# A change to a kernel

A Trainium2 kernel in raw Bass. Each change is traced through the code before it is run; then its result is given, and at the end why.

## The inputs

From the reference program:

~~~python
D_MODEL = 1024
BATCH = 1
SEQ = 512
DEPTH = 4
N_MIXERS = 3
N_NSA = (DEPTH + 2) // 3
N_SGU = (DEPTH + 1) // 3
N_POOL = DEPTH // 3
RMS_EPS = 1e-6
LN_EPS = 1e-5
NEG_INF = -1e30
FORCE_SCORE = 1e9
NSA_HEADS = 16
NSA_KV_GROUPS = 4
NSA_HPG = NSA_HEADS // NSA_KV_GROUPS
NSA_HEAD_DIM = D_MODEL // NSA_HEADS
CMP_BLOCK = 32
CMP_STRIDE = 16
CMP_HIDDEN = 4 * NSA_HEAD_DIM
SEL_BLOCK = 64
SEL_TOPN = 16
WINDOW = 512
NSA_QBLOCK = 64
NSA_IN = NSA_HEADS * NSA_HEAD_DIM + 6 * NSA_KV_GROUPS * NSA_HEAD_DIM + 3 * NSA_HEADS
ROPE_THETA = 500000.0
ROPE_DIM = NSA_HEAD_DIM // 4
SGU_GROUPS = 8
SGU_WIDTH = D_MODEL
SGU_GROUP_DIM = SGU_WIDTH // SGU_GROUPS
SGU_CHUNK = 128
POOL_WINDOWS = (2, 4, 8, 16)
POOL_GROUPS = len(POOL_WINDOWS)
POOL_WIDTH = D_MODEL
POOL_GROUP_DIM = POOL_WIDTH // POOL_GROUPS
FFN_HIDDEN = -(-8 * D_MODEL // (3 * 256)) * 256
kernel_name = 'hybrid_nsa_gmlp_pool_swiglu_trunk'
~~~

The reference program's inputs, by name, type and shape:

~~~text
x: float32 [1, 512, 1024]
positions: int32 [1, 512]
mix_norm: float32 [4, 1024]
ffn_norm: float32 [4, 1024]
final_norm: float32 [1024]
nsa_w_in: float32 [2, 1024, 2608]
nsa_cmp_pos_k: float32 [2, 32, 64]
nsa_cmp_k_w1: float32 [2, 2048, 256]
nsa_cmp_k_w2: float32 [2, 256, 64]
nsa_cmp_pos_v: float32 [2, 32, 64]
nsa_cmp_v_w1: float32 [2, 2048, 256]
nsa_cmp_v_w2: float32 [2, 256, 64]
nsa_w_out: float32 [2, 1024, 1024]
sgu_w_in: float32 [1, 1024, 2048]
sgu_ln_g: float32 [1, 1024]
sgu_ln_b: float32 [1, 1024]
sgu_w_s: float32 [1, 8, 128, 128]
sgu_b_s: float32 [1, 8, 128]
sgu_w_out: float32 [1, 1024, 1024]
pool_w_in: float32 [1, 1024, 1024]
pool_w_grp: float32 [1, 4, 256, 256]
pool_scale: float32 [1, 1024]
pool_w_out: float32 [1, 1024, 1024]
ffn_w_gate_up: float32 [4, 1024, 5632]
ffn_w_down: float32 [4, 2816, 1024]
~~~

## The kernel

This version passes the check below. Parts that the changes do not touch are left out, as marked.

~~~python
from contextlib import ExitStack
import numpy as np
import concourse.bass as bass
from concourse import mybir
F32 = mybir.dt.float32
F32R = mybir.dt.float32r
BF16 = mybir.dt.bfloat16
I32 = mybir.dt.int32
ALU = mybir.AluOpType
ACT = mybir.ActivationFunctionType
AX = mybir.AxisListType
P = 128
S = 512
D = 1024
MT = D // P
TT = S // P
HEADS, GROUPS, DH = 16, 4, 64
NCMP = 32
# ... lines 19 to 21 left out
RING = 4
RAW = 2
AHEAD = RING - 1
KCW = S + 16
POOL_PAD = 16
RMS_EPS, LN_EPS, NEG = 1e-6, 1e-5, -1e30
# ... lines 28 to 31 left out
(VC, KC, KS, KWIN, MIXED, GATE, W2, V, NSA_OUT) = (0, 2, 4, 6, 8, 24, 25, 26, 30)
# ... lines 33 to 37 left out
KEY_DMAS = 32
# ... lines 39 to 55 left out
PAR_COLS = _at
GATES = 3 * HEADS
CON = {"ident": 0, "causal": P, "tril": P + S, "cmask": 2 * P + S, "halves": 2 * P + S + TT * P,
       "end": 2 * P + S + TT * P + GATES}
CON_COLS = CON["end"]
class Plan:
    def __init__(self, mixers):
        self.mixers = mixers
        self.mix, self.ffn, self.nsa = [], [], []
        b = a = 0
        for kind, _ in mixers:
# ... lines 67 to 81 left out
        return sum(1 for c in self.plain if c < self.ffn[l])
    def plain_use(self, b):
        return sum(1 for c in self.plain if c <= b and c % RING == b % RING)
    def out_block(self, l):
        kind = self.mixers[l][0]
        return self.mix[l] + {"nsa": NSA_OUT, "sgu": SGU_OUT, "pool": POOL_OUT}[kind]
# ... lines 88 to 90 left out
    def norm_blocks(self, n):
        return self.out_block(n // 2) if n % 2 else self.part_block(n // 2 - 1, 2)[1]
ITEMS = GROUPS * TT
# ... lines 94 to 100 stand in the diff
        n = HEADS_PER_PACK[t_of(i)]
        out += [(i, 0, 1)] + [(i, r, n) for r in range(1, 9, n)]
# ... lines 103 to 123 stand in the diff
        return [(br, r // 2 + j) for j in range(2) for br in range(2)]
    return [((r + k - 1) // 4, (r + k - 1) % 4) for k in range(n)]
# ... lines 126 to 135 stand in the diff
    plan = Plan(mixers)
    ctx = ExitStack()
    with ctx:
        home = {}
        def sb(name, shape, dt):
            t = ctx.enter_context(nc.sbuf_tensor(name, shape, dt))
            home[name] = nc.sbuf_base - 4 * int(np.prod(shape[1:]))
            return t
        def over(name, shape, base, at, dt=F32):
            return nc.alloc_sbuf_tensor_at(name, shape, dt, offset=home[base] + 4 * at)
        def sem(name):
            return ctx.enter_context(nc.semaphore(name))
        x = sb("x", [P, MT, S], F32)
        xs_hi = sb("xs_hi", [P, MT, S], F32R)
        xs_lo = sb("xs_lo", [P, MT, S], F32R)
# ... lines 151 to 155 left out
        mix_hi = sb("mix_hi", [P, MT, S], F32R)
        mix_lo = sb("mix_lo", [P, MT, S], F32R)
# ... lines 158 to 160 left out
        vstat = sb("vstat", [P, S], F32)
        work = sb("work", [P, 2, S], F32)
        work2 = sb("work2", [P, 2, S], F32)
        rope = sb("rope", [P, 2, S], F32)
        vbd_all = sb("vbd_all", [P, GROUPS, 4, VW], F32)
        vcf = sb("vcf", [P, DH], F32)
# ... lines 167 to 172 stand in the diff
        causal_b = sb("causal_b", [P, S], BF16)
# ... lines 174 to 180 stand in the diff
        ncols = sb("ncols", [P, 2, 2 * TT], F32)
        lstd = sb("lstd", [P, 4, TT], F32)
        attn = over("attn", [P, MT, S], "xs_lo", 0)
        branch = over("branch", [P, 4, 4 * DH], "xs_hi", 4 * S)
# ... lines 185 to 188 left out
        xg = over("xg", [P, MT, S], "xs_hi", 0)
        bank = [ctx.enter_context(nc.psum_tensor(f"bank{i}", [P, S], F32)) for i in range(4)]
        pair = ctx.enter_context(nc.psum_tensor("bank45", [P, 2, S], F32))
# ... lines 192 to 201 stand in the diff
        key_lo = hid_lo[:, :, :].rearrange("p (r g) t -> p r g t", r=2)
        stage_hi, stage_lo = mix_hi[:, 0:4, :], mix_hi[:, 4:8, :]
        kc2 = big[:, :].rearrange("p (v g t) -> p v g t", v=2, g=GROUPS)
        qf = big[:, 0:MT * S].rearrange("p (m t) -> p m t", m=MT)
# ... lines 206 to 212 left out
        con = big[:, 0:CON_COLS]
# ... lines 214 to 218 left out
        def f32(ap):
            return ap.bitcast(F32)
# ... lines 221 to 235 left out
        block_done = sem("block_done")
# ... lines 237 to 246 left out
        con_ready, ones_ready, rope_step, rope_sin = (sem(n) for n in (
            "con_ready", "ones_ready", "rope_step", "rope_sin"))
        tab_ready = sem("tab_ready")
        rot_a, rot_b, rotated = sem("rot_a"), sem("rot_b"), sem("rotated")
        kc_rows, stage_hi_ready, stage_lo_ready, key_full = (sem(n) for n in (
            "kc_rows", "stage_hi_ready", "stage_lo_ready", "key_full"))
        kc_pad = sem("kc_pad")
        cm_full, ch_full, ch_turned, ch_ready = (sem(n) for n in (
            "cm_full", "ch_full", "ch_turned", "ch_ready"))
        kcmp_hi, vcmp_full = sem("kcmp_hi"), sem("vcmp_full")
        vbd_zero, vbd_ready, val_ones, val_done = (sem(n) for n in (
            "vbd_zero", "vbd_ready", "val_ones", "val_done"))
        gate_turned, gate_ready, gate_masked = sem("gate_turned"), sem("gate_ready"), sem("gate_masked")
# ... lines 260 to 266 stand in the diff
        v_gelu, ln_step, ln_var, ln_std, vn_ready, row_sums = (sem(n) for n in (
            "v_gelu", "ln_step", "ln_var", "ln_std", "vn_ready", "row_sums"))
        ws_masked, bias_ready, u_gelu, mixed, sv_ready, mix_full, mix_hi_ready, mix_lo_ready = (
            sem(n) for n in ("ws_masked", "bias_ready", "u_gelu", "mixed", "sv_ready", "mix_full",
                             "mix_hi_ready", "mix_lo_ready"))
        pool_step, d_full, d_hi, d_lo, grp_done, y_hi, y_lo, z_pad = (sem(n) for n in (
            "pool_step", "d_full", "d_hi", "d_lo", "grp_done", "y_hi", "y_lo", "z_pad"))
        last_square, most_squares, xg_ready, x_turned, y_act, y_dve = (sem(n) for n in (
            "last_square", "most_squares", "xg_ready", "x_turned", "y_act", "y_dve"))
# ... lines 276 to 285 stand in the diff
        def rows_to(n):
            return sum(1 for k in rows if k <= n)
        def cols_to(n):
            return sum(1 for k in range(n + 1) if k not in rows)
        rows = [n for n in range(plan.norms - 1) if n % 2 or mixers[n // 2][0] == "sgu"]
# ... lines 291 to 294 left out
        def wait_past(eng, sem_, value):
            if not (type(value) is int and value <= 0):
                eng.wait_ge(sem_, value)
# ... lines 298 to 310 left out
        block = ctx.enter_context(nc.Block())
        @block.sync
        def _(sp):
# ... lines 314 to 350 left out
        def _(gp):
# ... lines 352 to 364 left out
            def nsa(l, a):
                for c in range(8):
                    v, k0 = c // 4, 4 * (c % 4)
                    gp.wait_ge(kc_rows, 16 * a + 8 * (v + 1))
                    rows = bass.AP(tensor=big, offset=v * GROUPS * KCW + 2 * k0,
                                   ap=[[2 * GROUPS * KCW, P], [2, 4], [KCW, GROUPS], [16, NCMP]])
                    at = PAR["pos"] + 32 * plan.mixers[l][1] + 16 * v + k0
                    bias = bass.AP(tensor=par, offset=at, ap=[[PAR_COLS, P], [1, 4], [0, GROUPS], [0, NCMP]])
                    nc.gpsimd.tensor_tensor(cm[:, v, bass.ts(c % 4, S)].rearrange("p (k g n) -> p k g n", k=4, g=GROUPS),
                                            rows, bias, ALU.add).then_inc(cm_full, 1)
# ... lines 375 to 384 stand in the diff
                        nc.gpsimd.tensor_copy(vbd_all[NCMP * j:NCMP * (j + 1), g, j, 0:DH],
                                              vcf[NCMP * g:NCMP * (g + 1), :]).then_inc(vbd_ready, 1)
            def columns(n):
                k = cols_of.index(n) + 1
                gp.wait_ge(row_ready, n + 1)
                gp.dma_start(rows_at[k:k + 1, :], rrow[0:1, :]).then_inc(row_saved, 16)
                gp.wait_ge(row_saved, 16 * k)
                gp.dma_start(rcol[:, :, 0], rows_at[k, :].rearrange("(t p) -> p t", p=P),
# ... lines 393 to 406 stand in the diff
                gp.memset(vbd_all[NCMP * j:NCMP * (j + 1), :, j, DH:VW], 1.0).then_inc(vbd_zero, 1)
            gp.wait_ge(vbd_zero, 5)
# ... lines 409 to 419 left out
        def _(act):
# ... lines 421 to 449 left out
            def row(n):
# ... lines 451 to 502 left out
            def nsa(l, a):
# ... lines 504 to 563 left out
                nc.scalar.activation(vcf[:, :], bank[(B + W2) % RING][:, P:P + DH], ACT.Copy).then_inc(vcmp_full, 1)
                act.wait_ge(key_full, 16 * KEY_DMAS * (a + 1))
                for j in range(4):
                    if j == 3:
                        act.wait_ge(gate_turned, a + 1)
                        for t in range(TT):
# ... lines 570 to 579 stand in the diff
                nc.scalar.activation(rope[:, 1, :], work2[:, 0, :], ACT.Sin, scale=col("sign", 0)).then_inc(rope_sin, 1)
                nc.scalar.activation(rope[:, 0, :], tmp[:, 2, :], ACT.Sin).then_inc(rope_sin, 1)
            def queries_high(a, i):
                g, t = i // TT, t_of(i)
                for h in range(2):
# ... lines 585 to 611 stand in the diff
                    nc.scalar.activation(mix_hi[:, 2 * g:2 * g + 2, bass.ts(t, P)],
# ... lines 613 to 623 stand in the diff
                        out_high(i)
            def sgu(l):
                B, n = plan.mix[l], norm_of_mixer(l)
                for half in range(2):
# ... lines 628 to 640 left out
                    for t in range(TT):
                        src = bank[4 + t] if half else bank[(B + t) % RING]
# ... lines 643 to 696 left out
            nc.scalar.activation(ident[:, :], con[:, CON["ident"]:CON["ident"] + P], ACT.Copy).then_inc(con_ready, 1)
            nc.scalar.activation(halves[:, :], con[:, CON["halves"]:CON["halves"] + GATES], ACT.Copy
                                 ).then_inc(con_ready, 1)
            nc.scalar.activation(tril[:, :], con[:, CON["tril"]:CON["tril"] + P], ACT.Copy).then_inc(con_ready, 1)
            nc.scalar.activation(ident_b[:, :], con[:, CON["ident"]:CON["ident"] + P], ACT.Copy
                                 ).then_inc(con_ready, 1)
            nc.scalar.activation(causal_b[:, :], con[:, CON["causal"]:CON["causal"] + S], ACT.Copy
# ... lines 704 to 709 stand in the diff
                    nsa(l, a)
                    a += 1
                elif kind == "sgu":
# ... lines 713 to 730 left out
        def _(dve):
# ... lines 732 to 896 left out
            def nsa(l, a):
# ... lines 898 to 969 left out
                nc.vector.tensor_tensor(kc[:, :, 1, :],
                                        bank[(B + W2) % RING][:, 0:P].rearrange("p (g n) -> p g n", g=GROUPS),
# ... lines 972 to 981 stand in the diff
                        dve.wait_ge(val_done, (TT - 1) * a + t + 1)
                    else:
                        dve.wait_ge(block_done, B + V + 4)
                    nc.vector.tensor_scalar(val[:, t, :, 0:DH],
                                            bank[4 + t][:, :].rearrange("p (b c) -> p b c", c=DH),
                                            rcol[:, t, 0:1], None, ALU.mult).then_inc(taken, 1)
                dve.wait_ge(gate_ready, 4 * (a + 1))
# ... lines 989 to 995 stand in the diff
                for h in range(2):
                    dve.wait_ge(q_hi_ready, 2 * (ITEMS * a + i) + h + 1)
                    nc.vector.scalar_tensor_tensor(
                        out=q_by_half[g][64 - 64 * h:128 - 64 * h, h, :, bass.ts(t, P)],
                        in0=qf[64 * h:64 * h + 64, 2 * g:2 * g + 2, bass.ts(t, P)], scalar=DH ** -0.5,
# ... lines 1001 to 1042 stand in the diff
                    dve.wait_ge(den_step, 4 * (i0 + i) + 2)
                    wait_past(dve, cs_added, i0 + i)
                    nc.vector.tensor_tensor(
                        branch[:, 0:2, :].rearrange("p c (j v) -> p c j v", v=DH), o[:, :, :, 0:DH],
                        d.unsqueeze(3).broadcast_to([P, 2, 4, DH]), ALU.mult).then_inc(cs_scaled, 1)
                def normalize_w(i):
# ... lines 1049 to 1055 stand in the diff
                    dve.wait_ge(den_step, 4 * (i0 + i) + 4)
                    wait_past(dve, osum_ready, i0 + i)
                    nc.vector.tensor_tensor(
                        branch[:, 2, :].rearrange("p (j v) -> p j v", v=DH), o[:, :, 0:DH],
                        d.unsqueeze(2).broadcast_to([P, 4, DH]), ALU.mult).then_inc(w_scaled, 1)
                def out_low(i):
                    g, t = i // TT, t_of(i)
                    tiles = (slice(None), slice(2 * g, 2 * g + 2), bass.ts(t, P))
                    dve.wait_ge(o_hi_ready, i0 + i + 1)
# ... lines 1065 to 1083 stand in the diff
                        out_low(i)
            def sgu(l):
# ... lines 1086 to 1254 left out
        def _(pe):
            def mm(out_, w, v, start, stop):
                return nc.tensor.matmul(out_, w, v, start=start, stop=stop)
# ... lines 1258 to 1375 left out
            def nsa(l, a):
# ... lines 1377 to 1383 left out
                def rows(k):
                    if k == 2:
                        norm_row(n)
# ... lines 1387 to 1392 left out
                for j in range(MIXED):
                    first = B + j == 0
# ... lines 1395 to 1439 left out
                last.then_inc(block_done, 1)
                def turn_gates():
                    pe.wait_ge(taken, B + V)
                    for t in range(TT):
# ... lines 1444 to 1468 stand in the diff
                            mm(dst[:, bass.ts(j, 2 * NCMP)], q_home[g][:, j, bass.ts(t, P)],
                               kc[:, g, :, :].rearrange("p c n -> p (c n)"), j == 0, False)
                        last = mm(dst[:, 0:2 * P].rearrange("p (j c n) -> p j c n", j=4, c=2)[:, :, 0, :], ident_b[:, :],
# ... lines 1472 to 1516 stand in the diff
                    wait_past(pe, o_lo_ready, i0 + i)
# ... lines 1518 to 1554 stand in the diff
                    out_part(2, 0, 2)
                    pe.wait_ge(o_lo_ready, i0 + ITEMS)
# ... lines 1557 to 1563 stand in the diff
                pe.wait_ge(var_ready, n + 1)
# ... lines 1565 to 1596 left out
            def pool(l):
                B = plan.mix[l]
                n0 = norm_of_mixer(l)
# ... lines 1600 to 1607 left out
                for n in range(MT):
                    m, dst = grouped(l, n)
# ... lines 1610 to 1639 left out
            def turn(k):
                h, t = turned[k]
                pe.wait_ge(xg_ready, 4 * (h + 1))
                if turned_in[k] < RING:
                    pe.wait_ge(taken, plan.blocks - (s_end - turned_in[k]) % RING)
                if turned_in[k] == 5:
                    pe.wait_ge(most_squares, 1)
                if turned_in[k] == 6:
                    pe.wait_ge(var_ready, n + 1)
                for m in range(4):
                    last = nc.tensor.transpose(bank[turned_in[k]][:, bass.ts(m, P)], xg[:, 4 * h + m, bass.ts(t, P)],
                                               ident[:, :])
                last.then_inc(x_turned, 1)
# ... lines 1653 to 1670 left out
    for l, (kind, j) in enumerate(mixers):
# ... lines 1672 to 1696 left out
        both = np.stack([gate, lin], axis=1)
# ... lines 1698 to 1733 left out
    con = np.zeros((P, CON_COLS), np.float32)
# ... lines 1735 to 1748 left out
    plan = Plan(mixers)
# ... lines 1750 to 1765 left out
~~~

## The check

Each version is built for the chip and then run in the instruction-level simulator with its race detector on. The run must end, and the outputs must be finite and agree with the reference within bounds. A version can fail by a data race, a semaphore race, a deadlock, NaN or inf, wrong values, a read of memory that it has not written, or a refusal by the build. The simulator fills memory that was never written with NaN and refuses most reads of bytes that still belong to an earlier tile. The race detector takes semaphore waits and drains, with what follows from them, as order. Queue order serves between TensorE's matmuls and transposes, except in the row-tile case below; on another engine it does not order a compute instruction's write after an earlier compute instruction's read, whatever the distance. It also counts as data races, when nothing orders them, two engines on one PSUM bank and 32-partition quadrant, reads included; two matmuls from different row tiles of one tiling mode into one bank and quadrant; and two Pool instructions in which different Q7 cores both read or both write the same 16 partitions, the cores being counted from each operand's start partition. A wait on an engine's compute instruction covers its earlier compute instructions. Most reads of SBUF or PSUM bytes last written under another tensor's name are refused, padding included.

## Change 1, to the kernel above

~~~diff
--- before.py
+++ after.py
@@ -94,7 +94,7 @@
 HEADS_PER_PACK = (4, 2, 1, 1)
 VW = DH + 1
 def t_of(i):
-    return TT - 1 - i % TT
+    return i if i < TT else TT - 1 - i % TT
 def packs_of_layer():
     out = []
     for i in range(ITEMS):
@@ -103,21 +103,38 @@
     return out
 PACKS = packs_of_layer()
 NPACKS = len(PACKS)
-FIRST = [next(p for p, k in enumerate(PACKS) if k[0] == i) for i in range(ITEMS)]
-LAST_S = [max(p for p, k in enumerate(PACKS) if k[0] == i and (k[1] <= 4 or not t_of(i))) for i in range(ITEMS)]
-LAST_IN = [max(p for p in range(NPACKS) if p % 2 == k) for k in range(2)]
-LAST_W = [max(p for p, k in enumerate(PACKS) if k[0] == i) for i in range(ITEMS)]
-UPTO = [sum(1 if PACKS[q][1] == 0 else PACKS[q][2] for q in range(p)) for p in range(NPACKS + 1)]
-TURN, MULT = 2, 3
-SCALE, SUM_T, OUT_T = MULT + 1, MULT + 3, MULT + 4
-Q_HI = 5
-STEPS = NPACKS + OUT_T + 1
-EARLY, LATE = 2, 4
-BY_DVE = [False for _ in PACKS]
-DVE_PACKS = sum(BY_DVE)
-ACT_PACKS = NPACKS - DVE_PACKS
-def rank(p):
-    return sum(1 for k in range(p + 1) if BY_DVE[k] == BY_DVE[p])
+def blocks_of_layer():
+    out = []
+    for i in range(ITEMS):
+        out += [(i, -1, 0)] + [(i, br, kb) for br in range(2) for kb in range(t_of(i) + 1)]
+    return out
+def turns_of_layer():
+    out = []
+    for i in range(ITEMS):
+        mine = [("pack", p) for p in range(NPACKS) if PACKS[p][0] == i]
+        out += mine[:2] + ([("rows", i - 1)] if i else []) + mine[2:]
+    return out + [("rows", ITEMS - 1)]
+def diagonal(b):
+    return BLOCKS[b][1] >= 0 and BLOCKS[b][2] == t_of(BLOCKS[b][0])
+BLOCKS = blocks_of_layer()
+NBLOCKS = len(BLOCKS)
+FIRST_B = [BLOCKS.index((i, -1, 0)) for i in range(ITEMS)]
+LAST_S = [BLOCKS.index((i, 0, t_of(i))) for i in range(ITEMS)]
+LAST_W = [BLOCKS.index((i, 1, t_of(i))) for i in range(ITEMS)]
+TURNS = turns_of_layer()
+HEAD = 4
+def step_of(k):
+    if k < HEAD:
+        return k // 2 - 2
+    return max((k - HEAD) // 2, (4 * (k - 13)) // 5)
+TURNS_AT = {s: [k for k in range(len(TURNS)) if step_of(k) == s] for s in range(-2, NBLOCKS + 1)}
+TURN_OF_PACK = [TURNS.index(("pack", p)) for p in range(NPACKS)]
+TURN_OF_ROWS = [TURNS.index(("rows", i)) for i in range(ITEMS)]
+LAG = 3
+SCALE, SUM_T, OUT_T = LAG + 1, LAG + 3, LAG + 4
+Q_HI = 4
+QUERIES_AT = [step_of(TURN_OF_PACK[next(p for p in range(NPACKS) if PACKS[p][0] == i)]) - Q_HI for i in range(ITEMS)]
+STEPS = NBLOCKS + OUT_T + 1
 def units(p):
     i, r, n = PACKS[p]
     if t_of(i) == 0:
@@ -126,10 +143,10 @@
 def pack_width(p):
     i, r, n = PACKS[p]
     return P if r == 0 else n * P * (t_of(i) + 1)
-def score_bank(l0, p):
-    return (l0 + p % 2) % RING
-def turn_bank(l0, p):
-    return (l0 + 2 + p % 2) % RING
+def score_bank(l0, k):
+    return (l0 + k % 2) % RING
+def turn_bank(l0, b):
+    return (l0 + 2 + b % 2) % RING
 def items_at(s, marks, lag):
     return [i for i in range(ITEMS) if marks[i] + lag == s]
 def build(nc, x_in, positions, stream, params, consts, b_s, out, mixers=MIXERS):
@@ -167,6 +184,7 @@
         par = sb("par", [P, PAR_COLS], F32)
         ident = sb("ident", [P, P], F32)
         tril = sb("tril", [P, P], BF16)
+        allowed = sb("allowed", [P, P], BF16)
         ones = sb("ones", [P, P], F32R)
         halves = sb("halves", [P, GATES], F32)
         ident_b = sb("ident_b", [P, P], BF16)
@@ -174,7 +192,7 @@
         cmask_b = sb("cmask_b", [P, TT, P], BF16)
         kc = sb("kc", [P, GROUPS, 2, NCMP], F32R)
         gates = sb("gates", [P, TT, 3, HEADS], F32)
-        nmax = sb("nmax", [P, 4, 4], F32)
+        nmax_c = sb("nmax_c", [P, 4], F32)
         rden = sb("rden", [P, 3, 4], F32)
         bnst = sb("bnst", [P, TT, 2, 6], F32)
         mv = sb("mv", [P, TT, 2], F32)
@@ -192,10 +210,15 @@
         bank += [pair[:, 0, :], pair[:, 1, :]]
         bank += [ctx.enter_context(nc.psum_tensor(f"bank{i}", [P, S], F32)) for i in (6, 7)]
         tmp = tmp_all[:, 0:4 * S].rearrange("p (k t) -> p k t", k=4)
-        q_home = [mix_hi[:, 4:8, :], mix_hi[:, 4:8, :], xs_hi[:, 0:4, :], xs_hi[:, 0:4, :]]
+        q_home = [mix_hi[:, 4:8, :], mix_lo[:, 4:8, :], xs_hi[:, 0:4, :], xs_hi[:, 0:4, :]]
         q_by_half = [q.rearrange("p (jj h) t -> p h jj t", h=2) for q in q_home]
         val = tmp_all[:, :].rearrange("p (t b c) -> p t b c", t=TT, c=VW)
-        prob, pt = attn[:, 0:4, :], attn[:, 4:8, :]
+        pt = attn[:, 4:8, :]
+        qa = over("qa", [P, 2, S], "xs_lo", 0, F32R)
+        qa_by_half = qa[0:DH, :, :].rearrange("p s (jj h t) -> p s h jj t", jj=2, h=2)
+        unused = over("unused", [P, S], "xs_lo", 2 * S, BF16)
+        prob_c = over("prob_c", [P, 2, P], "xs_lo", 2 * S + S // 2)
+        nmax = over("nmax", [P, 2, 4, DH], "xs_lo", 3 * S)
         osum = branch[:, 3, :]
         vbd = [vbd_all[:, g, :, :].rearrange("p j v -> p (j v)") for g in range(GROUPS)]
         key_hi = hid_hi[:, :, :].rearrange("p (r g) t -> p r g t", r=2)
@@ -260,7 +283,10 @@
         q_hi_ready, q_lo_ready = sem("q_hi_ready"), sem("q_lo_ready")
         score_ready, max_ready, cmax_ready, prob_ready = (sem(n) for n in (
             "score_ready", "max_ready", "cmax_ready", "prob_ready"))
-        prob_t, pt_act, pt_dve, pv_done = sem("prob_t"), sem("pt_act"), sem("pt_dve"), sem("pv_done")
+        key_pad, allowed_ready, nmax_zero, rows_turned, rows_ready, qa_ready = (sem(n) for n in (
+            "key_pad", "allowed_ready", "nmax_zero", "rows_turned", "rows_ready", "qa_ready"))
+        block_ready, pt_ready, pt_masked, pv_done = (sem(n) for n in (
+            "block_ready", "pt_ready", "pt_masked", "pv_done"))
         den_step, cs_scaled, w_scaled, cs_added, osum_ready = (sem(n) for n in (
             "den_step", "cs_scaled", "w_scaled", "cs_added", "osum_ready"))
         osum_t, o_hi_ready, o_lo_ready = sem("osum_t"), sem("o_hi_ready"), sem("o_lo_ready")
@@ -276,10 +302,12 @@
         s_end = (plan.blocks - 1) % RING
         turned = [(h, t) for h in range(2) for t in range(TT)]
         turned_in = [4, 7, (s_end + 1) % RING, (s_end + 2) % RING, (s_end + 3) % RING, s_end, 5, 6]
-        def wait_copied(eng, a, p):
-            if p >= 0:
-                eng.wait_ge(pt_dve if BY_DVE[p] else pt_act,
-                            a * (DVE_PACKS if BY_DVE[p] else ACT_PACKS) + rank(p))
+        def wait_turn(eng, a, k):
+            kind, n = TURNS[k]
+            if kind == "pack":
+                eng.wait_ge(max_ready, NPACKS * a + n + 1)
+            else:
+                eng.wait_ge(rows_ready, ITEMS * a + n + 1)
         rows_at = nc.dram_tensor("rows_at", (len(mixers), S), F32).ap()
         def norm_steps(n):
             return sum(3 if by_row(k) else 5 for k in range(n))
@@ -375,10 +403,20 @@
                 for j in range(KS, MIXED):
                     for stage, key, ready in ((stage_hi, key_hi, stage_hi_ready), (stage_lo, key_lo, stage_lo_ready)):
                         gp.wait_ge(ready, 4 * a + j - KS + 1)
+                        gp.wait_ge(block_done, plan.mix[l] + MIXED + 2 * (2 * (j - KS) + (stage is stage_lo)) - 2)
                         for half in range(2):
                             for h in range(2):
                                 gp.dma_start(key[64 * h:64 * h + 64, (j - KS) // 2, 2 * (j % 2) + half, :],
                                              stage[64 * half:64 * half + 64, j - KS, :]).then_inc(key_full, 16)
+                gp.wait_ge(key_full, 16 * KEY_DMAS * (a + 1))
+                gp.wait_ge(cm_full, 8 * (a + 1))
+                for row in range(2):
+                    for br in range(2):
+                        if row + br:
+                            gp.wait_ge(key_pad, 4 * a + 2 * row + br)
+                        gp.memset(f32(key_lo[DH + 32 * row:DH + 32 * row + 1, br, :, :].rearrange("p g t -> p (g t)")),
+                                  1.0 if row == br else 0.0).then_inc(key_pad, 1)
+                gp.wait_ge(key_pad, 4 * (a + 1))
                 gp.wait_ge(vcmp_full, a + 1)
                 for g in range(GROUPS):
                     for j in range(4):
@@ -393,14 +431,16 @@
                              allow_slow_non_contiguous=True).then_inc(rcol_full, 16)
                 gp.wait_ge(rcol_full, 16 * k)
             def attention(l, a):
-                for i in range(ITEMS):
-                    e = ITEMS * a + i
-                    gp.wait_ge(cs_scaled, e + 1)
-                    wait_past(gp, osum_t, e)
-                    nc.gpsimd.tensor_tensor(osum, branch[:, 0, :], branch[:, 1, :], ALU.add).then_inc(cs_added, 1)
-                    gp.wait_ge(w_scaled, e + 1)
-                    gp.wait_ge(cs_added, e + 1)
-                    nc.gpsimd.tensor_tensor(osum, osum, branch[:, 2, :], ALU.add).then_inc(osum_ready, 1)
+                i0 = ITEMS * a
+                for s in range(STEPS):
+                    for i in items_at(s, LAST_S, SCALE + 1):
+                        gp.wait_ge(cs_scaled, i0 + i + 1)
+                        wait_past(gp, osum_t, i0 + i)
+                        nc.gpsimd.tensor_tensor(osum, branch[:, 0, :], branch[:, 1, :], ALU.add).then_inc(cs_added, 1)
+                    for i in items_at(s, LAST_W, SCALE + 1):
+                        gp.wait_ge(w_scaled, i0 + i + 1)
+                        gp.wait_ge(cs_added, i0 + i + 1)
+                        nc.gpsimd.tensor_tensor(osum, osum, branch[:, 2, :], ALU.add).then_inc(osum_ready, 1)
             gp.memset(vbd_all[:, :, :, :].rearrange("p g j v -> p (g j v)"), 0.0).then_inc(vbd_zero, 1)
             gp.wait_ge(vbd_zero, 1)
             for j in range(4):
@@ -570,10 +610,10 @@
                             nc.scalar.activation(gates[:, t, :, :].rearrange("p a b -> p (a b)"),
                                                  bank[turn_bank(B + NSA_OUT, 0)][:, P * t:P * t + 3 * HEADS], ACT.Sigmoid,
                                                  scale=rcol[:, t, 0:1]).then_inc(gate_ready, 1)
-                        attention(l, a, 0, EARLY)
+                        attention(l, a, -2, -1)
                     split_after(B + V + j, (B + V + j) % RING)
                     queries_high(a, j)
-                attention(l, a, EARLY, STEPS)
+                attention(l, a, -1, STEPS)
                 out_projection(l)
             def sines():
                 act.wait_ge(rope_step, ROPE_STEPS)
@@ -585,27 +625,31 @@
                     nc.scalar.activation(q_by_half[g][64 * h:64 * h + 64, h, :, bass.ts(t, P)],
                                          qf[64 * h:64 * h + 64, 2 * g:2 * g + 2, bass.ts(t, P)],
                                          ACT.Copy, scale=DH ** -0.5).then_inc(q_hi_ready, 1)
+            def queries_again(a, i):
+                g, t = i // TT, t_of(i)
+                if i > 1:
+                    act.wait_ge(block_ready, NBLOCKS * a + LAST_W[i - 2] + 1)
+                for h in range(2):
+                    nc.scalar.activation(qa_by_half[:, i % 2, h, :, :],
+                                         qf[64 * h:64 * h + 64, 2 * g:2 * g + 2, bass.ts(t, P)],
+                                         ACT.Copy, scale=DH ** -0.5).then_inc(qa_ready, 1)
             def attention(l, a, lo, hi):
-                p0, i0, u0, l0 = NPACKS * a, ITEMS * a, UPTO[NPACKS] * a, plan.out_block(l)
-                def copy_pack(p):
-                    if not BY_DVE[p]:
-                        w = pack_width(p)
-                        act.wait_ge(prob_t, p0 + p + 1)
-                        wait_past(act, pv_done, p0 + p - 3)
-                        nc.scalar.activation(pt[:, p % 4, 0:w], bank[turn_bank(l0, p)][:, 0:w], ACT.Copy
-                                             ).then_inc(pt_act, 1)
+                p0, i0, n0, l0 = NPACKS * a, ITEMS * a, NBLOCKS * a, plan.out_block(l)
+                def rows(i):
+                    queries_again(a, i)
+                    act.wait_ge(rows_turned, i0 + i + 1)
+                    nc.scalar.activation(qa[DH:P, i % 2, :], bank[score_bank(l0, TURN_OF_ROWS[i])][0:DH, :], ACT.Copy
+                                         ).then_inc(rows_ready, 1)
+                def block(b):
+                    w = P if BLOCKS[b][1] < 0 else S
+                    act.wait_ge(block_ready, n0 + b + 1)
+                    wait_past(act, pv_done, n0 + b - 3)
+                    nc.scalar.activation(pt[:, b % 4, 0:w], bank[turn_bank(l0, b)][:, 0:w],
+                                         ACT.Copy if BLOCKS[b][1] < 0 else ACT.Exp).then_inc(pt_ready, 1)
                 def exponents(p):
-                    i, r, n = PACKS[p]
-                    if r == 0:
-                        act.wait_ge(max_ready, u0 + UPTO[p] + 1)
-                        nc.scalar.activation(prob[:, p % 4, 0:P], prob[:, p % 4, 0:P], ACT.Exp).then_inc(prob_ready, 1)
-                    else:
-                        w = P * (t_of(i) + 1)
-                        for j in range(n):
-                            sc = prob[:, p % 4, bass.ts(j, w)]
-                            act.wait_ge(max_ready, u0 + UPTO[p] + j + 1)
-                            nc.scalar.activation(sc, sc, ACT.Exp, bias=nmax[:, p % 4, j:j + 1], scale=-1.0
-                                                 ).then_inc(prob_ready, 1)
+                    i = PACKS[p][0]
+                    act.wait_ge(max_ready, p0 + p + 1)
+                    nc.scalar.activation(prob_c[:, i % 2, :], prob_c[:, i % 2, :], ACT.Exp).then_inc(prob_ready, 1)
                 def out_high(i):
                     g, t = i // TT, t_of(i)
                     act.wait_ge(osum_t, i0 + i + 1)
@@ -613,11 +657,17 @@
                                          bank[7][:, 0:2 * P].rearrange("p (m q) -> p m q", m=2), ACT.Copy
                                          ).then_inc(o_hi_ready, 1)
                 for s in range(lo, hi):
-                    if 0 <= s - TURN < NPACKS:
-                        copy_pack(s - TURN)
-                    if s < NPACKS:
-                        exponents(s)
-                    for i in items_at(s, FIRST, -Q_HI):
+                    for k in TURNS_AT.get(s, []):
+                        if TURNS[k][0] == "rows":
+                            rows(TURNS[k][1])
+                    if 0 <= s < NBLOCKS:
+                        block(s)
+                    for k in TURNS_AT.get(s - 1, []):
+                        if TURNS[k][0] == "pack" and PACKS[TURNS[k][1]][1] == 0:
+                            exponents(TURNS[k][1])
+                    for i in items_at(s, QUERIES_AT, 0):
+                        if i >= 3 * TT:
+                            act.wait_ge(block_ready, n0 + LAST_W[i - TT] + 1)
                         if i >= TT:
                             queries_high(a, i)
                     for i in items_at(s, LAST_W, OUT_T):
@@ -704,6 +754,7 @@
                                  ).then_inc(con_ready, 1)
             nc.scalar.activation(cmask_b[:, :, :].rearrange("p a b -> p (a b)"),
                                  con[:, CON["cmask"]:CON["cmask"] + TT * P], ACT.Copy).then_inc(con_ready, 1)
+            nc.scalar.activation(allowed[:, :], tril[:, :], ACT.Copy, scale=1e30).then_inc(allowed_ready, 1)
             a = 0
             for l, (kind, _) in enumerate(plan.mixers):
                 if kind == "nsa":
@@ -972,10 +1023,10 @@
                                         f32(kc[:, :, 0, :]), ALU.subtract).then_inc(taken, 1)
                 for j in range(4):
                     if j == 3:
-                        attention(l, a, 0, EARLY)
+                        attention(l, a, -2, -1)
                     split_after(B + V + j, (B + V + j) % RING)
                     queries_low(a, j)
-                attention(l, a, EARLY, LATE)
+                attention(l, a, -1, 0)
                 nc.vector.memset(val[:, :, :, DH:VW], 1.0).then_inc(val_ones, 1)
                 for t in range(TT):
                     if t < TT - 1:
@@ -989,7 +1040,7 @@
                 nc.vector.tensor_scalar(gates[:, 0, 0, :], gates[:, 0, 0, :], col("anyvalid", 0), None, ALU.mult
                                         ).then_inc(gate_masked, 1)
                 dve.wait_ge(gate_masked, a + 1)
-                attention(l, a, LATE, STEPS)
+                attention(l, a, 0, STEPS)
                 out_projection(l)
             def queries_low(a, i):
                 g, t = i // TT, t_of(i)
@@ -1001,42 +1052,46 @@
                         in1=f32(q_by_half[g][64 * h:64 * h + 64, h, :, bass.ts(t, P)]), op0=ALU.mult,
                         op1=ALU.subtract).then_inc(q_lo_ready, 1)
             def attention(l, a, lo, hi):
-                p0, i0, u0, l0 = NPACKS * a, ITEMS * a, UPTO[NPACKS] * a, plan.out_block(l)
+                p0, i0, n0, l0 = NPACKS * a, ITEMS * a, NBLOCKS * a, plan.out_block(l)
                 def maximum(p):
                     i, r, n = PACKS[p]
+                    src = bank[score_bank(l0, TURN_OF_PACK[p])]
                     dve.wait_ge(score_ready, p0 + p + 1)
                     if r == 0:
-                        parts = bank[score_bank(l0, p)][:, 0:2 * P].rearrange("p (j c n) -> p j c n", j=4, c=2)
-                        sc = prob[:, p % 4, 0:P].rearrange("p (j n) -> p j n", j=4)
-                        wait_past(dve, prob_t, p0 + p - 3)
+                        parts = src[:, 0:2 * P].rearrange("p (j c n) -> p j c n", j=4, c=2)
+                        sc = prob_c[:, i % 2, :].rearrange("p (j n) -> p j n", j=4)
+                        if i == 0:
+                            nc.vector.memset(nmax[:, :, :, :].rearrange("p s j c -> p (s j c)"), 0.0
+                                             ).then_inc(nmax_zero, 1)
+                        if i > 1:
+                            dve.wait_ge(block_ready, n0 + FIRST_B[i - 2] + 1)
                         nc.vector.tensor_reduce(sc, parts.rearrange("p j c n -> p j n c"), AX.X, ALU.add
                                                 ).then_inc(cmax_ready, 1)
                         dve.wait_ge(cmax_ready, 2 * (i0 + i) + 1)
-                        nc.vector.tensor_reduce(nmax[:, p % 4, :], sc, AX.X, ALU.max, negate=True
-                                                ).then_inc(cmax_ready, 1)
+                        nc.vector.tensor_reduce(nmax_c[:, :], sc, AX.X, ALU.max, negate=True).then_inc(cmax_ready, 1)
                         dve.wait_ge(cmax_ready, 2 * (i0 + i) + 2)
                         nc.vector.tensor_tensor(
-                            sc, sc, nmax[:, p % 4, :].unsqueeze(2).broadcast_to([P, 4, NCMP]), ALU.add
+                            sc, sc, nmax_c[:, :].unsqueeze(2).broadcast_to([P, 4, NCMP]), ALU.add
                         ).then_inc(max_ready, 1)
                     else:
                         w = P * (t_of(i) + 1)
-                        wait_past(dve, prob_t, p0 + p - 3)
-                        for j in range(n):
-                            nc.vector.tensor_tensor_reduce(
-                                out=prob[:, p % 4, bass.ts(j, w)], in0=bank[score_bank(l0, p)][:, bass.ts(j, w)],
-                                in1=causal_b[:, S - w:S], scale=-1.0, scalar=-NEG, op0=ALU.add, op1=ALU.min,
-                                accum_out=nmax[:, p % 4, j:j + 1]).then_inc(max_ready, 1)
-                def copy_pack(p):
-                    if BY_DVE[p]:
-                        w = pack_width(p)
-                        dve.wait_ge(prob_t, p0 + p + 1)
-                        wait_past(dve, pv_done, p0 + p - 3)
-                        nc.vector.tensor_copy(pt[:, p % 4, 0:w], bank[turn_bank(l0, p)][:, 0:w]).then_inc(pt_dve, 1)
+                        dve.wait_ge(nmax_zero, a + 1)
+                        wait_past(dve, rows_turned, i0 + i - 1)
+                        for k, (br, j) in enumerate(units(p)):
+                            last = nc.vector.tensor_tensor_reduce(
+                                out=unused[:, 0:w], in0=src[:, bass.ts(k, w)], in1=causal_b[:, S - w:S], scale=-1.0,
+                                scalar=-NEG, op0=ALU.add, op1=ALU.min, accum_out=nmax[:, i % 2, j, 32 * br:32 * br + 1])
+                        last.then_inc(max_ready, 1)
+                def cover(b):
+                    share = pt[:, b % 4, :].rearrange("p (j q) -> p j q", j=4)
+                    dve.wait_ge(pt_ready, n0 + b + 1)
+                    nc.vector.tensor_tensor(share, share, allowed[:, :].unsqueeze(1).broadcast_to([P, 4, P]), ALU.min
+                                            ).then_inc(pt_masked, 1)
                 def normalize_cs(i):
                     g, t = i // TT, t_of(i)
                     d = rden[:, 0:2, :]
                     o = pair[:, :, 0:4 * VW].rearrange("p c (j v) -> p c j v", v=VW)
-                    dve.wait_ge(pv_done, p0 + LAST_S[i] + 1)
+                    dve.wait_ge(pv_done, n0 + LAST_S[i] + 1)
                     nc.vector.reciprocal(d, o[:, :, :, DH]).then_inc(den_step, 1)
                     dve.wait_ge(den_step, 4 * (i0 + i) + 1)
                     nc.vector.tensor_tensor(d, d, gates[:, t, 0:2, 4 * g:4 * g + 4], ALU.mult).then_inc(den_step, 1)
@@ -1049,7 +1104,7 @@
                     g, t = i // TT, t_of(i)
                     d = rden[:, 2, :]
                     o = bank[6][:, 0:4 * VW].rearrange("p (j v) -> p j v", v=VW)
-                    dve.wait_ge(pv_done, p0 + LAST_W[i] + 1)
+                    dve.wait_ge(pv_done, n0 + LAST_W[i] + 1)
                     nc.vector.reciprocal(d, o[:, :, DH]).then_inc(den_step, 1)
                     dve.wait_ge(den_step, 4 * (i0 + i) + 3)
                     nc.vector.tensor_tensor(d, d, gates[:, t, 2, 4 * g:4 * g + 4], ALU.mult).then_inc(den_step, 1)
@@ -1065,19 +1120,16 @@
                     nc.vector.tensor_tensor(mix_lo[tiles], bank[7][:, 0:2 * P].rearrange("p (m q) -> p m q", m=2),
                                             f32(mix_hi[tiles]), ALU.subtract).then_inc(o_lo_ready, 1)
                 for s in range(lo, hi):
-                    if s < NPACKS:
-                        maximum(s)
-                    if 0 <= s - TURN < NPACKS:
-                        copy_pack(s - TURN)
-                    for i in items_at(s, FIRST, 1 - Q_HI):
+                    for k in TURNS_AT.get(s, []):
+                        if TURNS[k][0] == "pack":
+                            maximum(TURNS[k][1])
+                    if 0 < s <= NBLOCKS and diagonal(s - 1):
+                        cover(s - 1)
+                    for i in items_at(s, QUERIES_AT, 0):
                         if i >= TT:
                             queries_low(a, i)
                     for i in items_at(s, LAST_S, SCALE):
-                        if t_of(i):
-                            normalize_cs(i)
-                    for i in items_at(s, LAST_S, SCALE - 1):
-                        if not t_of(i):
-                            normalize_cs(i)
+                        normalize_cs(i)
                     for i in items_at(s, LAST_W, SCALE):
                         normalize_w(i)
                     for i in items_at(s, LAST_W, OUT_T + 1):
@@ -1444,25 +1496,24 @@
                         last = mm(bank[turn_bank(B + NSA_OUT, 0)][:, P * t:P * t + GATES],
                                   work2[0:2 * GATES, 0, bass.ts(t, P)], halves[0:2 * GATES, :], True, True)
                     last.then_inc(gate_turned, 1)
-                steps, rest = attention(l, a)
+                turns, rest = attention(l, a)
                 def first_packs():
                     turn_gates()
                     pe.wait_ge(key_full, 16 * KEY_DMAS * (a + 1))
-                    steps(0, EARLY)
+                    pe.wait_ge(key_pad, 4 * (a + 1))
+                    turns(-2)
                 def next_packs():
                     pe.wait_ge(gate_ready, TT * (a + 1))
-                    steps(EARLY, LATE)
+                    turns(-1)
                 values(B + V, range(4, 8), {1: first_packs, 2: next_packs}, done=val_done)
                 rest()
                 out_projection(l, done=3)
             def attention(l, a):
-                p0, i0, u0, l0 = NPACKS * a, ITEMS * a, UPTO[NPACKS] * a, plan.out_block(l)
+                p0, i0, n0, l0 = NPACKS * a, ITEMS * a, NBLOCKS * a, plan.out_block(l)
                 def scores(p):
                     i, first, n = PACKS[p]
                     g, t = i // TT, t_of(i)
-                    dst = bank[score_bank(l0, p)]
-                    if p0 + p > 1:
-                        pe.wait_ge(max_ready, u0 + UPTO[p - 1] if p else u0 - PACKS[-1][2])
+                    dst = bank[score_bank(l0, TURN_OF_PACK[p])]
                     if first == 0:
                         pe.wait_ge(q_lo_ready, 2 * (i0 + i + 1))
                         for j in range(4):
@@ -1472,45 +1523,65 @@
                                   cmask_b[:, t, :].rearrange("p (j n) -> p j n", j=4), False, True)
                     elif t == 0:
                         for j in range(2):
-                            q = q_home[g][:, units(p)[2 * j][1], 0:P]
                             both = dst[:, bass.ts(j, 2 * P)].rearrange("p (b w) -> p b w", b=2)
-                            mm(both, q, key_hi[:, :, g, 0:P], True, False)
-                            last = mm(both, q, key_lo[:, :, g, 0:P], False, True)
+                            last = mm(both, q_home[g][:, units(p)[2 * j][1], 0:P], key_hi[:, :, g, 0:P], True, True)
                     else:
                         w = P * (t + 1)
                         for k, (br, j) in enumerate(units(p)):
-                            q = q_home[g][:, j, bass.ts(t, P)]
-                            mm(dst[:, bass.ts(k, w)], q, key_hi[:, br, g, 0:w], True, False)
-                            last = mm(dst[:, bass.ts(k, w)], q, key_lo[:, br, g, 0:w], False, True)
+                            last = mm(dst[:, bass.ts(k, w)], q_home[g][:, j, bass.ts(t, P)], key_hi[:, br, g, 0:w],
+                                      True, True)
                     last.then_inc(score_ready, 1)
-                def turn(p):
-                    wait_copied(pe, a, p - 2)
-                    chunks = pack_width(p) // P
-                    each = chunks if PACKS[p][1] == 0 else chunks // PACKS[p][2]
-                    for k in range(chunks):
-                        if k % each == 0:
-                            pe.wait_ge(prob_ready, u0 + UPTO[p] + k // each + 1)
-                        last = nc.tensor.transpose(bank[turn_bank(l0, p)][:, bass.ts(k, P)], prob[:, p % 4, bass.ts(k, P)],
-                                                   ident[:, :])
-                    last.then_inc(prob_t, 1)
-                def products(p):
-                    i, first, n = PACKS[p]
+                def turn_rows(i):
+                    pe.wait_ge(max_ready, p0 + max(p for p in range(NPACKS) if PACKS[p][0] == i) + 1)
+                    for j in range(4):
+                        last = nc.tensor.transpose(bank[score_bank(l0, TURN_OF_ROWS[i])][0:DH, bass.ts(j, P)],
+                                                   nmax[:, i % 2, j, :], ident[:, :])
+                    last.then_inc(rows_turned, 1)
+                def turns(s):
+                    for k in TURNS_AT.get(s, []):
+                        if k > 1:
+                            wait_turn(pe, a, k - 2)
+                        kind, n = TURNS[k]
+                        if kind == "pack":
+                            scores(n)
+                        else:
+                            turn_rows(n)
+                def block(b):
+                    i, br, kb = BLOCKS[b]
                     g, t = i // TT, t_of(i)
-                    wait_copied(pe, a, p)
-                    if first == 0:
+                    dst = bank[turn_bank(l0, b)]
+                    wait_past(pe, pt_ready, n0 + b - 1)
+                    if br < 0:
+                        pe.wait_ge(prob_ready, i0 + i + 1)
+                        last = nc.tensor.transpose(dst[:, 0:P], prob_c[:, i % 2, :], ident[:, :])
+                    else:
+                        if br == 0 and kb == 0:
+                            pe.wait_ge(qa_ready, 2 * (i0 + i + 1))
+                            pe.wait_ge(rows_ready, i0 + i + 1)
+                        mm(dst[:, :].rearrange("p (j q) -> p j q", j=4), key_hi[:, br, g, bass.ts(kb, P)],
+                           q_home[g][:, :, bass.ts(t, P)], True, False)
+                        last = mm(dst[:, :], key_lo[:, br, g, bass.ts(kb, P)], qa[:, i % 2, :], False, True)
+                    last.then_inc(block_ready, 1)
+                def products(b):
+                    i, br, kb = BLOCKS[b]
+                    g, t = i // TT, t_of(i)
+                    if diagonal(b):
+                        pe.wait_ge(pt_masked, 2 * (i0 + i) + br + 1)
+                    else:
+                        pe.wait_ge(pt_ready, n0 + b + 1)
+                    if br < 0:
                         if i == 0:
                             pe.wait_ge(taken, plan.mix[l] + NSA_OUT)
                             pe.wait_ge(val_ones, a + 1)
                             pe.wait_ge(vbd_ready, 16 * (a + 1))
                         wait_past(pe, cs_scaled, i0 + i)
-                        last = mm(bank[4][:, 0:4 * VW], pt[:, p % 4, 0:P], vbd[g], True, True)
+                        last = mm(bank[4][:, 0:4 * VW], pt[:, b % 4, 0:P], vbd[g], True, True)
                     else:
-                        if first == (5 if t else 1):
+                        if br == 1 and kb == 0:
                             wait_past(pe, w_scaled, i0 + i)
-                        for k, (br, j) in enumerate(units(p)):
-                            for kb in range(t + 1):
-                                last = mm(bank[5 + br][:, bass.ts(j, VW)], pt[:, p % 4, bass.ts(k * (t + 1) + kb, P)],
-                                          val[:, kb, g + GROUPS * br, :], kb == 0, kb == t)
+                        for j in range(4):
+                            last = mm(bank[5 + br][:, bass.ts(j, VW)], pt[:, b % 4, bass.ts(j, P)],
+                                      val[:, kb, g + GROUPS * br, :], kb == 0 and j == 0, kb == t and j == 3)
                     last.then_inc(pv_done, 1)
                 def turn_out(i):
                     pe.wait_ge(osum_ready, i0 + i + 1)
@@ -1518,37 +1589,31 @@
                     for m in range(2):
                         last = nc.tensor.transpose(bank[7][:, bass.ts(m, P)], osum[:, bass.ts(m, P)], ident[:, :])
                     last.then_inc(osum_t, 1)
-                def steps(lo, hi):
-                    for s in range(lo, hi):
-                        if s < NPACKS:
-                            scores(s)
-                        if 0 <= s - TURN < NPACKS:
-                            turn(s - TURN)
                 def out_part(k, lo, hi):
                     b = l0 + k
                     if lo == 0:
                         pe.wait_ge(w_lo_ready, b + 1)
                         if k < 2:
-                            pe.wait_ge(max_ready, u0 + UPTO[LAST_IN[k] + 1])
+                            wait_turn(pe, a, max(n for n in range(len(TURNS)) if n % 2 == k))
                         else:
-                            wait_copied(pe, a, LAST_IN[k % 2])
+                            pe.wait_ge(pt_ready, n0 + NBLOCKS - (NBLOCKS - 1 - k) % 2)
                         pe.wait_ge(o_lo_ready, i0 + ITEMS - TT)
                     for m in range(lo, hi):
                         last = mm3(bank[b % RING][:, :], wslot(b % RING, m * P), mix(m), m == 0, m == MT - 1)
                     if hi == MT:
                         last.then_inc(block_done, 1)
                 def rest():
-                    for s in range(LATE, NPACKS + SUM_T):
-                        steps(s, s + 1)
-                        if s == LATE:
-                            products(LATE - 1 - MULT)
-                        if 0 <= s - MULT < NPACKS:
-                            products(s - MULT)
+                    for s in range(NBLOCKS + SUM_T):
+                        turns(s)
+                        if s < NBLOCKS:
+                            block(s)
+                        if 0 <= s - LAG < NBLOCKS:
+                            products(s - LAG)
                         for i in items_at(s, LAST_W, SUM_T):
                             if i < ITEMS - 1:
                                 turn_out(i)
-                        if NPACKS <= s + 1 < NPACKS + MULT:
-                            k = s + 1 - NPACKS
+                        if NBLOCKS <= s + 1 < NBLOCKS + LAG:
+                            k = s + 1 - NBLOCKS
                             out_part(0, 2 * k, 2 * k + 2)
                     out_part(1, 0, MT - 2)
                     turn_out(ITEMS - 1)
@@ -1557,7 +1622,7 @@
                     out_part(0, MT - 2, MT)
                     out_part(1, MT - 2, MT)
                     out_part(2, 2, MT)
-                return steps, rest
+                return turns, rest
             def sgu(l):
                 B, n = plan.mix[l], norm_of_mixer(l)
                 values(B, [(B + t) % RING for t in range(TT)], {1: lambda: norm(n)}, MT * n)
~~~

### Trace

1. The diff, in order.
 - Schedule tables: `t_of` ascends for items 0–3 and descends for later ones. `BLOCKS`, `TURNS`, `step_of`, `TURNS_AT`, `FIRST_B`, `LAST_W` and `QUERIES_AT` replace the pack pipeline.
 - Buffers: `allowed` (BF16) and `nmax_c` are new. `q_home[1]` moves to `mix_lo[:, 4:8]`. `qa`, `unused`, `prob_c` and `nmax` overlay `xs_lo`.
 - Semaphores: `key_pad`, `nmax_zero`, `rows_turned`, `rows_ready`, `qa_ready`, `block_ready`, `pt_ready`, `pt_masked` and others.
 - Pool: `block_done` waits before the key DMAs, memsets of rows 64 and 96 of `key_lo`, a re-stepped `attention`.
 - ScalarE: `queries_again`, `rows`, `block`, `exponents`, and the write of `allowed`.
 - VectorE: `maximum` rewritten, `cover` added.
 - TensorE: `turn_rows`, `turns`, `block` and `products` replace `turn` and `steps`.

2. Overlay space. In fp32 words of `xs_lo`, `qa` takes 0–1023, `unused` 1024–1279 (512 BF16), `prob_c` 1280–1535, `nmax` 1536–2047, and `pt` starts at 2048. They are disjoint. Whether `values` still reads `xs_lo` when the first two turns write `prob_c` and `nmax` depends on lines left out; nothing is concluded there.

3. The mathematics of the added rows. `key_lo` row 64 is 1 for `br` 0, and row 96 is 1 for `br` 1. `nmax[:, i%2, j, 32*br]` transposes to the matching row of `qa[DH:P]`, and the other columns are zeroed by the memset. Each branch therefore adds its own negated maximum. An error in that shift is common to numerator and denominator, so it cancels.

4. Pool. Do the one-partition memsets conflict with neighbours across Q7 cores? `gp.wait_ge(cm_full, 8 * (a + 1))` stands before them, a `key_pad` wait between each pair, and `gp.wait_ge(key_pad, 4 * (a + 1))` before the `vbd_all` copies. The DMAs into the same bytes are closed by the full `key_full` wait. The largest added `block_done` value is `B + 20`, while the next step, `vcmp_full`, already needs block `B + 25`. Closed.

5. `allowed` is read by `cover`, and nothing waits on `allowed_ready`. `cover` waits on `pt_ready`, a later ScalarE instruction, which covers the earlier write. `allowed` itself reads `tril` on ScalarE, with three activations between and no wait. Successive reduces write `unused` with none either. Both are possible race concerns, left open.

6. Table values by hand. Items 0–7 have t = 0, 1, 2, 3, 3, 2, 1, 0, and item 8 has t = 3. Blocks per item are 1 + 2(t+1), that is 3, 5, 7, 9, 9, 7, 5, 3. So `FIRST_B` = 0, 3, 8, 15, 24, 33, 40, 45, 48.
 Packs per item: 3 for t = 0, 5 for t = 1, 9 for t = 2 or 3. With one rows turn in each item but 0, first turn indices are 0, 3, 9, 19, 29, 39, 49, 55, 59 for items 0–8.

7. Do rows arrive before their blocks? Rows 0 is turn 5, step 0, needed at block 1. Rows 3 is turn 31, step 14, needed at block 16. Rows 7 is turn 61, step 192 // 5 = 38, needed at block 46. The last is turn 119, step 84, needed at block 94. The placement is early enough in each.

8. Is the reuse of `qa` too early? At rows 7, ScalarE at step 38 waits for `LAST_W[5] + 1` = 40 block increments. TensorE's block 39 asks for `pt_ready` 38, and ScalarE has then finished blocks 0–37, exactly 38. That wait alone could be met.

9. Is the reuse of `prob_c` too early? `maximum` for a compressed pack runs `dve.wait_ge(block_ready, n0 + FIRST_B[i - 2] + 1)` when `i > 1`, because slot `i % 2` was item `i-2`'s until TensorE transposes it in block `FIRST_B[i-2]`.
 - Item 2: turn 9, step 2, needs `block_ready` 1. Met by block 0.
 - Item 6: turn 49, step 144 // 5 = 28, needs 25. Blocks 0–27 precede it on TensorE. Met.
 - Item 7: turn 55, step 168 // 5 = 33, needs 34. TensorE next waits for turn 55 at turn 57, step 176 // 5 = 35, after blocks 0–34, which give 35. Met.
 - Item 8: turn 59, step 4 × 46 // 5 = 184 // 5 = 36, needs `FIRST_B[6] + 1` = 41, so block 40 must have completed.

10. Following item 8 on TensorE. `rest` runs `turns(s)` and then `block(s)`. Step 36 issues turns 58 and 59 (4 × 45 // 5 = 36, 184 // 5 = 36) and block 36. Step 37 issues turn 60 (188 // 5 = 37) and block 37. Step 38 begins with turn 61, `("rows", 7)`. There `if k > 1: wait_turn(pe, a, k - 2)` waits on turn 59, the compressed pack of item 8, by `eng.wait_ge(max_ready, NPACKS * a + n + 1)`.
 At that point TensorE has issued blocks 0–37, so within this layer `block_ready` can reach only 38. VectorE needs 41 before the first `tensor_reduce` of that pack, and the pack's `max_ready` comes only from its final `tensor_tensor`.

11. Can another increment release either side? `block_ready` is incremented only in TensorE's `block`, once per block. Block 38 follows turn 61 in the same queue, and block 40 is two steps later still. `max_ready` rises only in `maximum`, in pack order on VectorE, which is stopped at item 8's pack; later packs are behind it and cannot raise the count. The Trainium skill on the hierarchy states that the engines have separate instruction streams meeting only through semaphores, so nothing else breaks the cycle. The cycle is TensorE turn 61 → `max_ready` of turn 59 → VectorE → `block_ready` 41 → TensorE block 40, behind turn 61.

12. Other places, briefly. `q_home[2]` and `q_home[3]` share `xs_hi[:, 0:4]`. Item 12's queries come at step 60 − 4 = 56 and wait for `LAST_W[8]` = 56, which ScalarE's own block 56 has just met. `nmax` is guarded by `rows_turned`, and `pt` by `pv_done` four blocks back. `nmax_c` rewrites follow a score wait that covers the earlier pack's `max_ready`.

13. Weighing. The race concerns of step 5 and the `xs_lo` lifetime of step 2 are only possible. The cycle of steps 9–11 holds on every schedule, in the first NSA layer, at item 8. The forecast is that TensorE and VectorE wait on each other for ever and the run does not end.

Verdict before the run: it deadlocks (chance of passing: 4 in 100).

### Result

The version failed with a data race.

~~~text
RaceCondition: Single-core race (core 0)
READ(tril) without proper synchronization with prior op WRITE(tril) which is Activation instruction #30, but this READ is only synchronized with Activation instructions through #10.
Prior Instruction I-919 : ACT Activation out=[dt.bfloat16@tril_set:[[128, 128], [1, 128]]] in=[dt.float32@big_set+640:[[4224, 128], [1, 128]], 0, 1, 0] func=ActivationFunctionType.Copy  update:S[con_ready]++1
Current Instruction I-923 : ACT Activation out=[dt.bfloat16@allowed_set:[[128, 128], [1, 128]]] in=[dt.bfloat16@tril_set:[[128, 128], [1, 128]], 0, 1000000000000000000000000000000, 0] func=ActivationFunctionType.Copy  update:S[allowed_ready]++1
~~~

## Trying a fix

The message names a read of `tril` by I-923, which writes `allowed`. The prior write, I-919, is Activation #30, and the reader is synchronized only through #10. Three activations stand between them, but no `con_ready` wait, and ScalarE queue order does not serve; step 5 left this open. The added `allowed` line set it off. It needs no `tril`: `con` holds the source of `tril`. Before the `cmask_b` copy, a wait on that copy's `con_ready` also covers this read of `con`. The cycle of steps 9 to 11 is a second fault: turn 61 comes at step 38, item 8 needs 41 blocks. Recounted, item 12 has turn 91 at step 62 against 65 blocks, and rows 15 has turn 119 at step 84 against 88. Offset 9 from turn 59 gives 41, 65 and 88.

~~~diff
--- before.py
+++ after.py
@@ -127,5 +127,5 @@
     if k < HEAD:
         return k // 2 - 2
-    return max((k - HEAD) // 2, (4 * (k - 13)) // 5)
+    return max((k - HEAD) // 2, (4 * (k - (13 if k < 59 else 9))) // 5)
 TURNS_AT = {s: [k for k in range(len(TURNS)) if step_of(k) == s] for s in range(-2, NBLOCKS + 1)}
 TURN_OF_PACK = [TURNS.index(("pack", p)) for p in range(NPACKS)]
@@ -753,7 +753,8 @@
             nc.scalar.activation(causal_b[:, :], con[:, CON["causal"]:CON["causal"] + S], ACT.Copy
                                  ).then_inc(con_ready, 1)
+            nc.scalar.activation(allowed[:, :], con[:, CON["tril"]:CON["tril"] + P], ACT.Copy, scale=1e30
+                                 ).then_inc(allowed_ready, 1)
             nc.scalar.activation(cmask_b[:, :, :].rearrange("p a b -> p (a b)"),
                                  con[:, CON["cmask"]:CON["cmask"] + TT * P], ACT.Copy).then_inc(con_ready, 1)
-            nc.scalar.activation(allowed[:, :], tril[:, :], ACT.Copy, scale=1e30).then_inc(allowed_ready, 1)
             a = 0
             for l, (kind, _) in enumerate(plan.mixers):
~~~

`allowed` no longer depends on a ScalarE result, and the later `con_ready` increment likely protects `con` from reuse. The delayed turns satisfy the block counts, while rows 8 and 12 arrive at steps 49 and 73, exactly before the blocks that need them. Turns before 59 keep their steps, so rows 3 is not late. The lifetime of `xs_lo` under the first turns, and other first-use hazards in left-out lines, remain the main risks. Chance of passing: 52 in 100.

The patched version failed with a data race.

~~~text
RaceCondition: Single-core race (core 0)
WRITE(unused_58) without proper synchronization with prior op WRITE(unused_58) which is DVE instruction #139, but this WRITE is only synchronized with DVE instructions through #137.
Prior Instruction I-4728 : DVE TENSOR_TENSOR_REDUCE_ADD_MIN wait:S[nmax_zero]>=1 out=[dt.bfloat16@unused_58_set:[[512, 128], [1, 128]], dt.float32@nmax_60_set:[[512, 128], [1, 1]]] in=[dt.float32@bank3_set:[[512, 128], [1, 128]], dt.bfloat16@causal_b_set+384:[[512, 128], [1, 128]], 1000000000000000000000000000000, -1] isa_opcode=174 verify=True op_name=TENSOR_TENSOR_REDUCE_ADD_MIN rd1_en=True subdim=0 shape=CustomDveShape.TTSS imm2=0.0 row=1 perf_max=0 stateful=False 
[cut]
~~~

### A second try, on top of the first

The `tril` race is gone; one that it hid now shows, and this run has not yet tested the turn schedule. The message concerns two writes of `unused`: the prior one is I-4728, DVE instruction #139, while the later write is synchronized only through #137. The current instruction is cut off. In `maximum`, the loop over `units(p)` gives every reduce the same `out=unused[:, 0:w]`, and only the last increments `max_ready`; VectorE queue order does not serve. The change replaced separate `prob` slices by this scratch, as step 5 suspected. Each later reduce must wait for its predecessor, and the first reduce of a pack for the preceding pack. A `reduced` count serves the n − 1 earlier reduces of a pack, and `max_ready` at `p0 + p` serves the boundary. Separate scratch slices would still need waits on reuse.

~~~diff
--- before.py
+++ after.py
@@ -104,4 +104,5 @@
 PACKS = packs_of_layer()
 NPACKS = len(PACKS)
+REDUCED = [sum(k[2] - 1 for k in PACKS[:p]) for p in range(NPACKS + 1)]
 def blocks_of_layer():
     out = []
@@ -286,4 +287,5 @@
         key_pad, allowed_ready, nmax_zero, rows_turned, rows_ready, qa_ready = (sem(n) for n in (
             "key_pad", "allowed_ready", "nmax_zero", "rows_turned", "rows_ready", "qa_ready"))
+        reduced = sem("reduced")
         block_ready, pt_ready, pt_masked, pv_done = (sem(n) for n in (
             "block_ready", "pt_ready", "pt_masked", "pv_done"))
@@ -1079,5 +1081,9 @@
                         dve.wait_ge(nmax_zero, a + 1)
                         wait_past(dve, rows_turned, i0 + i - 1)
+                        dve.wait_ge(max_ready, p0 + p)
                         for k, (br, j) in enumerate(units(p)):
+                            if k:
+                                last.then_inc(reduced, 1)
+                                dve.wait_ge(reduced, REDUCED[NPACKS] * a + REDUCED[p] + k)
                             last = nc.vector.tensor_tensor_reduce(
                                 out=unused[:, 0:w], in0=src[:, bass.ts(k, w)], in1=causal_b[:, S - w:S], scale=-1.0,
~~~

Every scratch write now follows a wait on the one before it. Packs of 4, 2 and 1 units add 3, 1 and 0 counts, and `REDUCED[NPACKS]` carries them into the second NSA layer. The waits name only earlier VectorE work, so they form no new cycle. The schedule recount still has exact meetings at several items, and the `xs_lo` lifetime and any race past this message are untested. One more semaphore should be affordable. Chance of passing: 62 in 100.

The patched version passed the check.

Both races named by the runs are gone, and the run ends; the patched version was not run on a chip. The patch cures them. The schedule hunk entered with the `tril` hunk, and no run ever reached the cycle without it, so its need rests on the recount. Each reduce in a pack now waits for the one before it, and turns from 59 come three or four steps later. No printed line reads `unused`, so the waits between its writes change no value that is used; they give the order that the check asks for. Separate `unused` slices would need such waits only where a slice is reused. The waits on `con_ready` that guard `con` against reuse stand in lines left out, so that part of the first try rests on the run that passed.

## Why change 1 failed

The rule, from the check's description, is that order comes from semaphore waits and drains. Queue order on ScalarE or VectorE does not supply it, and an increment does nothing until someone waits. Before the change, nothing read `tril` to build `allowed`.

The second run adds the rule for scratch: bytes that nobody reads still need order between two writes. Before the change each unit wrote its own slice of `prob[:, p % 4]`, and reuse stood behind a wait on `prob_t`.

Whether a chip would be harmed by the `tril` read is unclear. The Trainium skill's VectorE page measures stale same-engine reads between consecutive operations and says one intervening DVE operation removes them. Here the engine is ScalarE, and three activations intervene.

The trace in hindsight. Step 5 found both pairs that the runs reported, the `tril` read and the rewritten `unused`, then left them open, and step 13 called them "only possible". Under the check's stated rule a missing same-engine wait is reported regardless of schedule. The setup copies come before any layer and the first packs before item 8, so both races precede the cycle.

The cycle of steps 9–11 recounts correctly: turn 61 at step 38 waits for turn 59, whose pack needs `block_ready` 41 while only blocks 0–37 have been issued. No run reached it. The trace stopped at item 8, and step 8 tested the reuse of `qa` at rows 7 alone; item 12's compressed pack fails by the same kind of count, and rows 15 by the count for `qa`. In the patched version turn 61 comes at step 41, after block 40 is issued.

To carry over. When a new instruction reads or writes bytes that the same non-TensorE engine wrote earlier, at whatever distance, or writes bytes that it read earlier, look for a wait or a drain that covers the earlier instruction. The wait may be on that instruction's semaphore, on a later compute instruction's of that engine, or on another engine's that itself waited for it. If none stands there, rank the race by program position ahead of a later deadlock.
